# A change to a kernel

A Trainium2 kernel in Tile. Each change is traced through the code before it is run; then its result is given, and at the end why.

## The inputs

From the reference program:

~~~python
D_MODEL = 1024
BATCH = 1
SEQ = 128
DEPTH = 2
DEC_BATCH = 1
DEC_SEQ = 512
PAST_LEN = 128
GRID_W = 64
N_AH_LAYERS = (DEPTH + 1) // 2
N_ML_LAYERS = DEPTH // 2
A_HEADS = 4
A_KV_HEADS = 2
A_GROUP = A_HEADS // A_KV_HEADS
A_HEAD_DIM = 128
A_Q = A_HEADS * A_HEAD_DIM
A_KV = A_KV_HEADS * A_HEAD_DIM
Q_BLOCK = 128
ROPE_THETA = 10000.0
HY_CH = D_MODEL // 2
HY_BANDS = 8
HY_EMB = 1 + 2 * HY_BANDS
HY_W = 64
HY_TARGET = 1e-2
HY_FAST_PCT = 0.3
HY_SLOW_PCT = 1.5
HY_MAX_DECAY = math.log(HY_TARGET) / HY_FAST_PCT
HY_MIN_DECAY = math.log(HY_TARGET) / HY_SLOW_PCT
AH_IN = A_Q + 2 * A_KV + 3 * HY_CH
AH_OUT = A_Q + HY_CH
ML_HEADS = 8
ML_HEAD_DIM = D_MODEL // ML_HEADS
ML_W = ML_HEADS * ML_HEAD_DIM
ML_IN = 4 * ML_W + 4 * ML_HEADS
ML_CHUNK = 64
D_FF = 2816
NORM_EPS = 1e-6
NEG_BIG = -1e30
kernel_name = 'hybrid_diffusion_step'
~~~

The reference program's inputs, by name, type and shape:

~~~text
x_prompt: float32 [1, 128, 1024]
x_sample: float32 [1, 512, 1024]
cache_attn_k: float32 [1, 1, 128, 2, 128]
cache_attn_v: float32 [1, 1, 128, 2, 128]
state_mlstm_C: float32 [1, 1, 2, 8, 128, 128]
state_mlstm_n: float32 [1, 1, 2, 8, 128]
state_mlstm_m: float32 [1, 1, 2, 8]
c: float32 [1, 1024]
c_ctx: float32 [1024]
w_mod: float32 [2, 1024, 6144]
b_mod: float32 [2, 6144]
norm_mix_pre: float32 [2, 1024]
norm_mix_post: float32 [2, 1024]
norm_ffn_pre: float32 [2, 1024]
norm_ffn_post: float32 [2, 1024]
ffn_w_up: float32 [2, 1024, 5632]
ffn_conv_w: float32 [2, 3, 5632]
ffn_conv_b: float32 [2, 5632]
ffn_w_down: float32 [2, 2816, 1024]
ah_w_in: float32 [1, 1024, 2560]
ah_w_out: float32 [1, 1024, 1024]
attn_q_norm: float32 [1, 128]
attn_k_norm: float32 [1, 128]
hy_conv_w: float32 [1, 3, 1536]
hy_conv_b: float32 [1, 1536]
hy_w1: float32 [1, 17, 64]
hy_b1: float32 [1, 64]
hy_w2: float32 [1, 64, 64]
hy_b2: float32 [1, 64]
hy_w3: float32 [1, 64, 1024]
hy_b3: float32 [1, 1024]
hy_sin_freq: float32 [1, 2, 64]
hy_skip: float32 [1, 512]
ml_w_in: float32 [1, 1024, 4128]
ml_b_gates: float32 [1, 32]
ml_conv_w: float32 [1, 3, 2048]
ml_conv_b: float32 [1, 2048]
ml_head_norm: float32 [1, 1024]
ml_w_out: float32 [1, 1024, 1024]
~~~

## The kernel

This version passes the check below. Parts that the changes do not touch are left out, as marked.

~~~python
import math
from contextlib import ExitStack
import numpy as np
import concourse.bass as bass
import concourse.tile as tile
from concourse import mybir
from concourse._compat import with_exitstack
F32 = mybir.dt.float32
FR = mybir.dt.float32r
I32 = mybir.dt.int32
BF = mybir.dt.bfloat16
AF = mybir.ActivationFunctionType
ALU = mybir.AluOpType
AX = mybir.AxisListType
P = 128
D = 1024
KT = D // P
LS, LP = 512, 128
T = LS + LP
NTT = T // P
FF = 2816
NJ = FF // P
CUT = 384
HALVES = ((0, 1, 2), (3, 4))
EPS = 1e-6
DH = 128
# ... lines 27 to 29 left out
HE = 17
HW = 64
# ... lines 32 to 44 left out
    VEC[_name] = (_n, _n + _w)
    _n += _w
NV = _n
# ... lines 48 to 56 stand in the diff
    TIGHT = 4000.0
    def __init__(self):
        self.t = dict.fromkeys(("PE", "DVE", "ACT", "POOL", "SP"), 0.0)
        self.wrote = {}
        self.last = {}
        self.sides = []
        self.ready = set()
        self.cap = {"mm": 3, "aux": 2}
# ... lines 65 to 70 stand in the diff
    @property
    def clock(self):
        return self.t["PE"]
    @property
    def urgent(self):
        return any(s[5] for s in self.sides)
# ... lines 77 to 81 left out
        for st, n in d[1:]:
# ... lines 83 to 87 left out
    def avail(self, aps):
        t = 0.0
        for ap in aps:
            nm, bl = self.blocks(ap)
            w = self.wrote.get(nm)
# ... lines 93 to 112 stand in the diff
            for q in bl:
                w[q] = f
        for o in list(outs) + list(ins):
            x = self.last.get(o.name)
            if x is None or x[0] < f:
                self.last[o.name] = (f, eng)
        self.fin = max(self.fin, f)
    def side_after(self, *aps):
        self.after = self.avail(aps)
    def side_free(self, ap):
        self.after = self.last[ap.name][0]
    def spawn(self, gen, after=(), low=0.0, lead=None, urgent=False):
        t = max(self.clock, self.avail(after))
        self.sides.append([t, gen, (), low, self.LEAD if lead is None else lead, urgent])
# ... lines 127 to 134 left out
    def step(self, s):
        keep, self.fin = self.fin, 0.0
        s[2] = ()
        try:
            d = next(s[1])
        except StopIteration:
            self.sides = [x for x in self.sides if x is not s]
            self.fin = keep
            return
        s[0] = max(self.fin, s[0])
        if self.after is not None:
            s[0], self.after = max(self.clock, self.after), None
        if isinstance(d, (list, str)):
            s[2] = d
        elif d is not None:
            s[0] = self.clock + d
        self.fin = keep
    def pump(self):
        while True:
# ... lines 154 to 158 left out
            else:
                spare = self.TIGHT if self.urgent else self.SPARE
# ... lines 161 to 170 left out
        assert w is not None, [(x[1].__name__, x[2]) for x in self.sides]
        self.step(self.sides[n])
    def until(self, t):
        self.pump()
        while True:
            w, n = self.first()
            if w is None or w >= max(t, self.clock):
                return
            self.step(self.sides[n])
    def need(self, keys):
        for k in keys:
            while k not in self.ready:
                self.advance()
# ... lines 184 to 190 left out
    def got(self, kind, ap):
# ... lines 192 to 194 left out
        self.last[ap.name] = (t, "")
    def gave(self, kind, ap):
        self.slots[kind].append(self.last[ap.name][0])
# ... lines 198 to 217 stand in the diff
            r = f(*args, **kw)
            isap = lambda a: hasattr(a, "free_size")
            aps = [a for a in args if isap(a)]
            ins = aps[1:] + [a for k, a in kw.items() if isap(a) and k != "accum_out"]
            outs = aps[:1] + [a for k, a in kw.items() if k == "accum_out"]
            if op == "dma_start":
# ... lines 224 to 231 stand in the diff
                    for q in bl:
# ... lines 233 to 246 stand in the diff
        self.vector, self.scalar = Lane(od, nc.vector, "DVE"), Lane(od, nc.scalar, "ACT")
        self.gpsimd, self.sync = Lane(od, nc.gpsimd, "POOL"), Lane(od, nc.sync, "SP")
@with_exitstack
def hybrid_step(ctx: ExitStack, tc: tile.TileContext, A: dict, O: dict):
    od = Order()
# ... lines 252 to 254 left out
    wp = ctx.enter_context(tc.tile_pool(name="wp", bufs=3))
    rw = ctx.enter_context(tc.tile_pool(name="rw", bufs=3))
    mw = ctx.enter_context(tc.tile_pool(name="mw", bufs=2))
# ... lines 258 to 262 left out
    def const(shape, name, src=None, dt=F32):
# ... lines 264 to 267 left out
    def page(name, dt=F32):
        return pp.tile([P, 648], dt, tag="pg", name=name)
    def row(name, dt=F32):
        return rp.tile([P, D], dt, tag="row", name=name)
# ... lines 272 to 277 left out
    def aux(name):
        t = auxp.tile([P, 512], F32, tag="aux", name=name)
        od.got("aux", t)
        return t
    def MM(out, lhsT, rhs, start=True, stop=True):
        r = nc.tensor.matmul(out, lhsT, rhs, start=start, stop=stop)
# ... lines 284 to 295 stand in the diff
    nc.vector.memset(ones, 1.0)
    ones1 = const([P, 1], "ones1")
    onesr = const([P, P], "onesr", dt=FR)
    nc.scalar.copy(onesr, ones)
# ... lines 300 to 302 left out
    def split(h, l, src, eng=None, copy=nc.scalar.copy):
        copy(h, src)
        (eng or nc.vector).tensor_tensor(l, src, h.bitcast(F32), op=ALU.subtract)
    def rsqrt(ss, n, scale, name, eps=EPS, v=None):
# ... lines 307 to 317 left out
        return y
    SPLIT3 = ((0, 0), (1, 0), (0, 1))
# ... lines 320 to 328 stand in the diff
                yield
    def fm_task(src, act, name, evac, needs=()):
        def run(w):
            od.need(needs)
# ... lines 333 to 337 left out
            od.gave("mm", ps)
        return Task(run, src)
    def fm_head(specs, act, needs_a, needs_b):
        n_ = len(specs)
        specs = specs[3:] + specs[:3]
# ... lines 343 to 360 stand in the diff
                    pl = st[m][:, 512:1024]
                else:
# ... lines 363 to 369 stand in the diff
                if not own:
                    od.gave("aux", pl)
                left[m] -= 1
                if not left[m]:
                    od.gave("mm", st[m])
                if held and not RB:
                    release()
            return Task(run, None if n >= n_ - 3 else specs[n][0])
        back = list(range(max(0, n_ - 3), n_)) + list(range(max(0, n_ - 3)))
        return [early(n) for n in range(n_)] + [late(n) for n in back]
# ... lines 380 to 388 stand in the diff
        st = []
        def take(n):
            def run(w):
                st.append(w)
                yield
            return Task(run, specs[n][0], hold=True)
        def all_(_):
# ... lines 396 to 399 left out
            for k in range(KT):
                od.need([("k", k)])
                for n in range(3):
# ... lines 403 to 406 left out
                    if k == KT - 1:
                        if n < RB0:
                            release()
                        specs[n][2]([(ps[n][:, P : P + T], 0, T)])
                        od.gave("mm", ps[n])
                        if n >= RB0:
# ... lines 413 to 444 stand in the diff
                        yield
                        return
                    for i in tiles:
                        if n == 0 and apart(i):
                            pss[i] = []
# ... lines 450 to 455 left out
                        if n == nk - 1 and apart(i):
                            for c in range(2):
                                for m in range(nk - keep, nk):
                                    step(m, i, (c,))
                            release()
                            finish(dict((x, pss[x]) for x in tiles), tiles)
                            continue
# ... lines 463 to 488 stand in the diff
        w = lambda t: V(wname, t * nm + m)
        for ps, c0, c1 in parts:
            nc.scalar.activation(z[:, c0:c1], ps, AF.Identity, bias=V(bname, m), scale=w(1))
        for ps, c0, c1 in parts:
            for a, b in ((0, LS), (LS, T)):
# ... lines 494 to 504 left out
    def mod_shift(l, s, pt, bias):
# ... lines 506 to 509 left out
        src = m if bias else pt3
# ... lines 511 to 523 left out
        while len(early["tiles"]) < min(n, len(early["blocks"])):
            q = len(early["tiles"])
# ... lines 526 to 528 left out
            early["tiles"].append(t)
    def mod_early(l, s, whole):
        st = {}
# ... lines 532 to 536 left out
        def finish():
            r = st["r"]
            yield
            yield "aux"
            pt = aux(f"modt{l}{s}")
            for k in range(KT):
                MM(pt[:, 2 * k : 2 * k + 2], r[0 : nr + 1, k * P : (k + 1) * P], V("comb", nr - 2, 2, 0, nr + 1))
            mod_shift(l, s, pt, False)
        def make(n, k):
            src = A["w_mod"][l, k * 256 : (k + 1) * 256, s * D + n * 512 : s * D + n * 512 + 512]
            src = src.rearrange("(j p) c -> p j c", p=P)
# ... lines 548 to 550 left out
            def run(w):
# ... lines 552 to 555 left out
                parts, c = ([early["tiles"][q]], sc) if whole else (w, scr)
# ... lines 557 to 572 left out
    def mod_section(l, s):
        def finish():
            yield
            if s not in (2, 5) and (l, s) in NOFOLD:
                yield "aux"
                pt = aux(f"modt{l}{s}")
                for k in range(KT):
                    for g in range(2):
                        MM(pt[:, 2 * k + g : 2 * k + g + 1], acc[g][:, k * P : (k + 1) * P], ones[:, 0:1])
                mod_shift(l, s, pt, True)
                return
            if s not in (2, 5):
                t, a, b = mw.tile([P, D], F32, tag="mw", name=f"modf{l}{s}"), slice(0, 64), slice(64, P)
                nc.sync.dma_start(t[a, :], acc[0][b, :])
                nc.sync.dma_start(t[b, :], acc[1][a, :])
                yield
                nc.vector.tensor_tensor(t[a, :], t[a, :], acc[0][a, :], op=ALU.add)
# ... lines 590 to 595 stand in the diff
                    MM(pt[:, 2 * k : 2 * k + 2], t[:, k * P : (k + 1) * P], V("half", 0, 2))
                mod_shift(l, s, pt, True)
                return
            for g in range(2):
                t = row(f"gate{l}{s}{g}")
                h = mw.tile([P, D], FR, tag="mw", name=f"moda{l}{s}{g}")
                low = mw.tile([P, D], FR, tag="mw", name=f"modb{l}{s}{g}")
                split(h, low, acc[g])
                od.side_after(low)
                for n in range(2):
                    c = slice(n * 512, n * 512 + 512)
                    yield "aux"
                    pb = aux(f"modp{l}{s}{g}{n}")
                    MM(pb, onesr, h[:, c], True, False)
                    MM(pb, onesr, low[:, c], False, True)
                    nc.vector.tensor_tensor(t[:, c], pb, gain[:, c], op=ALU.mult)
                    od.gave("aux", pb)
                mods[l, s, g] = t
            od.ready.add(("mod", l, s))
        def load(k):
            w = mw.tile([P, D], F32, tag="mw", name=f"mw{l}{s}{k}")
# ... lines 617 to 623 left out
        elif (l, s) not in WHOLE:
            prod = [(row(f"modp{l}{s}"), slice(0, D))]
        if s in (2, 5):
            bias = [page(f"modc{l}{s}{n}") for n in range(2)]
# ... lines 628 to 631 left out
            src = A["post_mix" if s == 2 else "post_ffn"][l : l + 1, :]
# ... lines 633 to 655 left out
        od.side_after(*acc)
        yield
        yield from finish()
    PAGES = ((0, 3), (0, 4))
    WHOLE = ()
# ... lines 661 to 666 stand in the diff
            yield from mod_section(l, s)
    SLACK0 = 4000.0
# ... lines 669 to 672 left out
    def spawn_mods(slack, *sections, keys=()):
        def run(_):
# ... lines 675 to 683 stand in the diff
            od.side_after(xs[i])
            yield
# ... lines 686 to 725 stand in the diff
        for j, i in enumerate(tiles):
            od.side_after(xs[i])
            yield
            nc.scalar.activation(junk, xs[i], AF.Square, accum_out=ss[:, j : j + 1])
        yield
        r = rsqrt(ss, len(tiles), 1.0 / D, f"x{tiles[0]}")
# ... lines 732 to 745 left out
    def first_mod(xT, act):
        yield [("xT", i) for i in range(NTT)] + [("mod", 0, 0), ("mod", 0, 1)]
        sh, gs = mods[0, 0], mods[0, 1]
        act = act()
        for k in range(KT):
            y = xT[k]
            nc.vector.tensor_scalar(y[:, 0:LS], y[:, 0:LS], gs[:, k, 0:1], sh[:, k, 0:1], op0=ALU.mult, op1=ALU.add)
            nc.scalar.activation(y[:, LS:T], y[:, LS:T], AF.Identity, bias=sh[:, k, 1:2], scale=gs[:, k, 1:2])
            split(act[k][0][:, 0:T], act[k][1][:, 0:T], y[:, 0:T], nc.gpsimd if k % 3 == 2 else nc.vector)
            od.ready.add(("k", k))
            yield 0
# ... lines 757 to 763 stand in the diff
        yield [("mod", l, s)] + [("mod", 1, 4)] * (l == 0 and s == 5)
        junk = page(name + "j").bitcast(BF)[:, 0:D]
        if WARM and tiles[0] == 0 and nxt is not None:
# ... lines 767 to 774 stand in the diff
            yield 0
        od.side_after(ss)
        yield
        r = rsqrt(ss, n, 1.0 / D, name)
        for j, i in enumerate(tiles):
            nc.vector.scalar_tensor_tensor(xs[i], t[i], r[:, j : j + 1], xs[i], op0=ALU.mult, op1=ALU.add)
            yield 0
            if nxt is None:
# ... lines 783 to 789 stand in the diff
        ti, tj = row("lti"), row("ltj")
        junk = page("lj").bitcast(BF)[:, 0:D]
        yield [("mod", l, 5)]
        H = [slice(0, 512), slice(512, 1024)]
        gi, gj = (mods[l, 5, 0 if x < 4 else 1] for x in tiles)
        nc.scalar.activation(junk, pss[i], AF.Square, accum_out=ss[:, 0:1])
        nc.vector.tensor_tensor(ti, pss[i], gi, op=ALU.mult)
# ... lines 797 to 823 left out
        nc.vector.tensor_scalar(x, ps, V(bname, 0, 1, 0, HW), V(fname, 0, 1, 0, HW), op0=ALU.add, op1=ALU.mult)
# ... lines 825 to 830 left out
    def block(b):
        if b == 4:
            return slice(LS, T)
        t0 = (b // 2) + 2 * P * (b % 2)
        return slice(t0, t0 + 2 * P - 1, 2)
    hy = {}
    def forward(ft, src_c, src_s, cols, C, S, name):
        n = cols.stop - cols.start
        for comp, src, dst in ((0, src_c, C), (1, src_s, S)):
            one = n <= 256
# ... lines 841 to 858 left out
    def filters():
        z, w = hy["z"], hy["w"]
        hh = [page(f"hyh{n}") for n in range(2)]
        nc.gpsimd.memset(hh[1][HW:P, :T], 0.0)
        nc.gpsimd.memset(hh[1][HW : HW + 1, :T], 1.0)
        src, wt = z[:HE], w[:HE, 0:HW]
# ... lines 865 to 884 left out
        ps = mm(f"hyf{b}")
# ... lines 886 to 903 left out
    G = []
# ... lines 905 to 912 left out
        ps = mm("gpp")
# ... lines 914 to 927 left out
    vx, vt, yv, mix = {}, {}, {}, {}
# ... lines 929 to 950 left out
        ps = aux(f"iy{i}")
# ... lines 952 to 963 left out
        ps = aux(f"iz{i}")
# ... lines 965 to 976 left out
        cols = slice(hf * 256, hf * 256 + 256)
# ... lines 978 to 980 left out
        ps = aux(f"vpp{hf}")
# ... lines 982 to 1023 left out
    at = {}
# ... lines 1025 to 1069 left out
        tk = slice(i * P, (i + 1) * P)
# ... lines 1071 to 1080 left out
    scale = DH ** -0.5
    def scores(kv, i, a):
        h, nm = 2 * kv + a, f"{2 * kv + a}{i}"
        tk = slice(i * P, (i + 1) * P)
        nk = 5 if i < 4 else 1
        ps = mm(f"s{nm}")
# ... lines 1087 to 1097 left out
        nc.scalar.activation(p, s, AF.Exp, bias=mx, scale=scale, accum_out=su)
        od.gave("mm", ps)
        return p, su, rr
    def attend():
        order = [(0, i) for i in range(4)] + [(1, 0), (1, 1), (0, 4), (1, 2), (1, 3), (1, 4)]
        units = [(kv, i, a) for kv, i in order for a in range(2)]
        pth, seen = {}, {}
        def transposed(u, p):
            kv, i, a = u
            nk = 5 if i < 4 else 1
# ... lines 1108 to 1113 left out
        def values(u):
            kv, i, a = u
            nk = 5 if i < 4 else 1
            h, tk = 2 * kv + a, slice(i * P, (i + 1) * P)
# ... lines 1118 to 1129 left out
        def unit(n, u):
            kv, i, a = u
            nk = 5 if i < 4 else 1
# ... lines 1133 to 1145 left out
        for n, u in enumerate(units):
            od.spawn(unit(n, u), lead=ALEAD)
    ATN = 17
    MXN = 5
    def out_proj(mix, wname, order, l, nxt, xs, halves, name):
        r = []
# ... lines 1152 to 1166 stand in the diff
        return [(tag, l, i) for i in tiles]
    DEFER = 1
    WARM = 1
    def up_specs(l, act, hid):
        specs = []
        st = {}
# ... lines 1173 to 1190 left out
            specs.append((A["w_up"][l, NJ + j], f"u{l}{j}", value(j)))
        return specs
    NPRE, PREH = 5, 5
# ... lines 1194 to 1200 stand in the diff
            c0, c1 = HALVES[g][0] * P, HALVES[g][-1] * P + P
            hh, hl = page(f"hh{l}{k}{g}", FR), page(f"hl{l}{k}{g}", FR)
            split(hh[:, 0 : c1 - c0], hl[:, 0 : c1 - c0], hid[k][:, c0:c1])
            cur[g, k] = hh, hl
        for t in tm_tasks(
                lambda k, i, g: [x[:, (i - HALVES[g][0]) * P : (i - HALVES[g][0]) * P + P] for x in cur[g, k]],
# ... lines 1207 to 1225 stand in the diff
    ml = {}
    def gates(parts):
        gi, gf = page("gi")[:R, :T], page("gf")[:R, :T]
        for pg, c0, c1 in parts:
            nc.scalar.activation(gi[:, c0:c1], pg[0:R], AF.Identity, bias=V("gb", 0, 1, 0, R))
            nc.scalar.activation(gf[:, c0:c1], pg[64 : 64 + R], AF.Identity, bias=V("gb", 0, 1, 64, 64 + R))
        od.spawn(gate_chain(gi, gf))
    def gate_chain(gi, gf):
# ... lines 1234 to 1243 left out
        nc.scalar.activation(t1, t1, AF.Exp, scale=-1.0)
        nc.scalar.activation(t1, t1, AF.Ln, bias=1.0)
# ... lines 1246 to 1248 left out
        for rows, d in ((f8, lambda ap: ap), (b8, lambda ap: ap[:, ::-1])):
# ... lines 1250 to 1272 left out
        nc.scalar.activation(em, m_, AF.Exp, scale=-1.0)
# ... lines 1274 to 1302 left out
        ps = aux("wsp")
        MM(ps[:, 0:80], ones[:R, :], wsd.rearrange("p d h c -> p (d h c)"))
        wsb = cst.tile([P, 2, 8, 5], F32, tag="wsb", name="wsb")
        nc.scalar.copy(wsb.rearrange("p d h c -> p (d h c)"), ps[:, 0:80])
        od.gave("aux", ps)
        ml.update(mhl=mhl, sel=sel, col=col, wsb=wsb)
# ... lines 1309 to 1315 stand in the diff
        def silu2(m, key, name):
            def f(ps):
                z = conv(ps, "mw", "mb", m, 16, "z" + name)
# ... lines 1319 to 1363 left out
    def direction(h, d, q, v1, kw, ssb, cb, hs, co):
# ... lines 1365 to 1368 left out
        lhs = bc(sel[:, g : g + 1], [104, P])
# ... lines 1370 to 1394 left out
        ps = mm(f"it{nm}")
# ... lines 1396 to 1408 left out
        ps = mm(f"in{nm}")
# ... lines 1410 to 1437 left out
    def head_mix(h):
# ... lines 1439 to 1446 left out
        ps = mm(f"kT{h}")
        for c in range(5):
            TR(ps[:, c * P : (c + 1) * P], k[:, c * P : (c + 1) * P])
        kw = []
# ... lines 1451 to 1458 left out
        ps = mm(f"ST{h}")
# ... lines 1460 to 1479 left out
        ps = mm(f"hT{h}")
# ... lines 1481 to 1492 left out
    def u_spec(m):
        def f(ps):
            z = conv(ps, "hw", "hb", m, 12, f"zh{m}")
            zz[m] = z
            if m >= 8:
                od.spawn(gated_value(m - 8, zz.pop(m - 4), zz.pop(m)), lead=HLEAD)
                if m == 8:
                    od.spawn(hyena_rest(), lead=HLEAD)
            elif m < 4:
                od.spawn(hy_out(m, zz.pop(m)), lead=OLEAD)
        return (A["w_u"][m], f"u{m}", f)
    def hyena_rest():
# ... lines 1505 to 1511 stand in the diff
    BLEAD = 2500.0
    FLEAD = 1750.0
# ... lines 1514 to 1534 left out
    xs = [None] * NTT
# ... lines 1536 to 1545 left out
    tasks.append(spawn_mods(SLACK2, (1, 0), (1, 1), (0, 5), (1, 3), (1, 4), keys=[("hid", 0, J0)]))
# ... lines 1547 to 1551 left out
    tasks.append(Task(consts1))
    hsp = [(A["w_gate"], "gates", gates)] + [value_specs(h) for h in range(NMH - VLAG)]
    hs3 = [head_specs(h) for h in range(NMH)]
    hu = []
    for h in range(NMH + LAG):
# ... lines 1557 to 1563 stand in the diff
    ts.insert(8, spawn_mods(SLACK3, (1, 2), keys=act_keys("am", 1, range(NTT))))
    tasks += ts
    act3 = Lazy("a3")
    tasks += out_proj(mix1, "w_out1", list(range(8)), 1, act3, xs, HALVES, "o1")
# ... lines 1568 to 1571 left out
    tasks.append(Task(fin_n))
    tasks.append(spawn_mods(SLACK4, (1, 5), keys=[("hid", 1, J1)]))
    tasks += ffn(1, act3, None, xs)
# ... lines 1575 to 1581 stand in the diff
            t = wt_tasks[state["dma"]]
            t.raw = rw.tile([P, 1024], F32, tag="raw", name=f"wr{state['dma']}")
            three = len(t.src.shape) == 3
            if state["dma"] >= 3:
                od.dma = max(od.dma, od.last[wt_tasks[state["dma"] - 3].raw.name][0])
            nc.sync.dma_start(t.raw.rearrange("p (j c) -> p j c", j=2) if three else t.raw, t.src)
            state["dma"] += 1
# ... lines 1589 to 1595 stand in the diff
                od.need(t.keys)
            elif q > n + ahead or not all(k in od.ready for k in t.keys):
                return done
# ... lines 1599 to 1621 stand in the diff
    od.idle = lambda: prefetch(9)
    def load_x0(tiles):
        for i in tiles:
            nc.sync.dma_start(xa[i], A["x"][i * P : (i + 1) * P, :])
    xa = [row(f"xa{i}") for i in range(NTT)]
# ... lines 1627 to 1663 left out
def _consts():
# ... lines 1665 to 1698 left out
    for b in range(4):
        t0 = (b // 2) + 2 * P * (b % 2)
# ... lines 1701 to 1703 left out
    row = np.repeat(np.arange(LS // 64), 64).astype(np.float32)
# ... lines 1705 to 1719 left out
def _layout(i):
    f = np.float32
    A = _consts()
# ... lines 1723 to 1726 left out
    def cols(v):
        return v.reshape(-1, P).T
# ... lines 1729 to 1795 left out
def kernel(**inputs):
# ... lines 1797 to 1800 left out
    A = {k: nc.dram_tensor(f"in_{k}", a.shape, mybir.dt.from_np(a.dtype), kind="ExternalInput").ap()
# ... lines 1802 to 1816 left out
~~~

## The check

Each version is built for the chip and then run in the instruction-level simulator with its race detector on. The run must end, and the outputs must be finite and agree with the reference within bounds. A version can fail by a data race, a semaphore race, a deadlock, NaN or inf, wrong values, a read of memory that it has not written, or a refusal by the build. The simulator fills memory that was never written with NaN and refuses most reads of bytes that still belong to an earlier tile. Tile gives a tile its slot at its first write; tiles of one tag take their slots in the order in which the code first writes them, while other ready work may be reordered; a deadlock over slots is found when the kernel is built.

## Change 1, to the kernel above

~~~diff
--- before.py
+++ after.py
@@ -48,9 +48,9 @@
 def bc(ap, shape):
     return ap.broadcast_to(list(shape))
 class Order:
-    LAT = 125.0
+    WAKE = {"PE": 55.0, "DVE": 40.0, "ACT": 40.0, "POOL": 80.0}
     TICK = 10240.0 / 3
-    WARM = 1275.0
+    WARM = 1300.0
     LEAD = 2500.0
     SPARE = 8000.0
     GUARD = 0.0
@@ -65,6 +65,7 @@
         self.slots = {k: [0.0] * n for k, n in self.cap.items()}
         self.fin = 0.0
         self.ticks = {}
+        self.port = {"DVE": 0.0, "POOL": 0.0}
         self.after = None
         self.dma = 0.0
         self.idle = lambda: False
@@ -93,20 +94,25 @@
             if w:
                 t = max([t] + [w[q] for q in bl if q in w])
         return t
-    def issue(self, eng, cost, outs, ins, lat=0.0, rows=1.0):
-        t = max(self.t[eng], self.avail(ins) + self.LAT)
+    def issue(self, eng, cost, outs, ins, lat=0.0, act=0.0, shared=False):
+        t = self.avail(ins)
         for o in outs + [i for i in ins if str(i.space) == bass.MemoryType.PSUM]:
             x = self.last.get(o.name)
             if x is not None and x[1] != eng:
-                t = max(t, x[0] + self.LAT)
+                t = max(t, x[0])
+        t = max(self.t[eng], t + self.WAKE.get(eng, 0.0))
+        if shared:
+            t = max(t, self.port["POOL" if eng == "DVE" else "DVE"])
         if eng == "PE":
             q = int(t // self.TICK)
-            self.ticks[q] = self.ticks.get(q, 0.0) + cost * rows
+            self.ticks[q] = self.ticks.get(q, 0.0) + act
             if self.ticks.get(q - 1, 0.0) < self.WARM:
                 cost *= 2
         e = t + cost
         self.t[eng] = e
         f = e + lat
+        if shared:
+            self.port[eng] = f
         for o in outs:
             nm, bl = self.blocks(o)
             w = self.wrote.setdefault(nm, {})
@@ -198,20 +204,26 @@
 class Lane:
     def __init__(self, od, engine, key):
         self.od, self.engine, self.key = od, engine, key
-    def cost(self, op, outs, ins):
+    def cost(self, op, outs, ins, accum):
+        big = max(outs + ins, key=lambda a: a.free_size())
         n = 1
-        for d in max(outs + ins, key=lambda a: a.free_size()).shape[1:]:
+        for d in big.shape[1:]:
             n *= d
-        psum = any(str(a.space) == bass.MemoryType.PSUM for a in outs + ins)
+        one = lambda a: a.free_size() == 1 and n > 1
+        wide = [a for a in ins if not one(a)]
+        ptrs = len(ins) - len(wide)
+        psum = any(str(a.space) == bass.MemoryType.PSUM for a in wide)
+        near = [a for a in wide if str(a.space) != bass.MemoryType.PSUM]
         if self.key == "DVE":
-            if op in ("tensor_scalar", "tensor_copy") and not psum:
-                return 0.52 * n + 70 + (60 if len(ins) > 1 else 0)
-            return 1.04 * n + (130 if psum else 70)
+            fast = op in ("tensor_scalar", "tensor_copy") and not psum and str(outs[0].space) != bass.MemoryType.PSUM
+            d = (0.52 if fast else 1.04) * n + 150 + 62 * ptrs
+            return (d + 25, 0, False) if op in ("tensor_reduce", "reciprocal") else (d - 85, 85, fast or len(near) > 1)
         if self.key == "ACT":
-            return 0.833 * n + 95 + (145 if len(ins) > 1 else 0)
+            d = 0.833 * n + (170 if psum else 195) + 90 * ptrs
+            return (d + 60, 0, False) if accum else (d - 95, 95, False)
         if op == "tensor_tensor":
-            return 2.3 * n + 25
-        return 1.05 * n + 25
+            return 2.16 * n + 100, 70, True
+        return 1.0 * n + 15, 70, op != "memset"
     def __getattr__(self, op):
         f = getattr(self.engine, op)
         def call(*args, **kw):
@@ -224,8 +236,8 @@
                 t = self.od.t
                 n = outs[0].nbytes()
                 self.od.issue("SP", 70.0, [], [])
-                self.od.dma = max(self.od.dma, self.od.t["SP"], self.od.avail(ins)) + n / 400.0
-                f_ = self.od.dma + 2000.0
+                self.od.dma = max(self.od.dma, self.od.t["SP"], self.od.avail(ins)) + n / 300.0
+                f_ = self.od.dma + 1900.0
                 for o in outs:
                     nm, bl = self.od.blocks(o)
                     w = self.od.wrote.setdefault(nm, {})
@@ -233,14 +245,15 @@
                         w[q] = f_
                 self.od.fin = max(self.od.fin, f_)
                 return r
-            self.od.issue(self.key, self.cost(op, outs, ins), outs, ins)
+            occ, lat, shared = self.cost(op, outs, ins, "accum_out" in kw)
+            self.od.issue(self.key, occ, outs, ins, lat, shared=shared)
             return r
         self.__dict__[op] = call
         return call
 class Task:
-    def __init__(self, run, src=None, prep=None, hold=False, keys=(), spare=False):
+    def __init__(self, run, src=None, prep=None, hold=False, keys=(), away=False):
         self.run, self.src, self.prep, self.hold, self.keys = run, src, prep, hold, keys
-        self.spare, self.w = spare, None
+        self.away, self.w = away, None
 class Bunch:
     def __init__(self, nc, od):
         self.tensor = nc.tensor
@@ -284,12 +297,15 @@
         n = 1
         for d in rhs.shape[1:]:
             n *= d
-        t = max(107.0, n / 2.4 + 2.5)
-        t = t if rhs.dtype == FR else max(214.0, 4 * n / 2.4 + 5.0)
-        od.issue("PE", t, [out], [lhsT, rhs], 100.0, lhsT.shape[0] / P)
+        k = lhsT.shape[0] / P
+        if rhs.dtype == FR:
+            od.issue("PE", max(57.0, 0.4453 * n + 4.0), [out], [lhsT, rhs], 162.0, n / 2.4 * k)
+        else:
+            od.issue("PE", 2 * max(112.0, n / 1.2 + 4.0), [out], [lhsT, rhs], 165.0, n / 0.6 * k)
     def TR(out, in_, idn=None):
         r = nc.tensor.transpose(out, in_, ident if idn is None else idn)
-        od.issue("PE", 107.0, [out], [in_], 100.0)
+        n = in_.shape[0]
+        od.issue("PE", max(60.0, n / 1.2 + 2.5), [out], [in_], 165.0, n / 1.2)
     vec = const([P, NV], "vec", A["vec"])
     ident = const([P, P], "ident", A["ident"])
     ones = const([P, P], "ones")
@@ -320,9 +336,12 @@
     def mm3(out, lhs, rhs, first=True, last=True):
         for q, (a, b) in enumerate(SPLIT3):
             MM(out, lhs[a], rhs[b], first and q == 0, last and q == 2)
-    def fm_part(out, w, act, c0, c1):
+    def fm_part(out, w, act, c0, c1, needs=None):
         for k in range(KT):
-            if k % 2 == 0:
+            if needs is not None:
+                od.need([(*needs, k)])
+                od.until(od.avail([x[:, k * P : (k + 1) * P] for x in w] + [x[:, c0:c1] for x in act[k]]))
+            elif k % 2 == 0:
                 od.until(od.avail([x[:, k * P : (k + 2) * P] for x in w] + [x[:, c0:c1] for x in act[k] + act[k + 1]]))
             mm3(out, [x[:, k * P : (k + 1) * P] for x in w], [x[:, c0:c1] for x in act[k]], k == 0, k == KT - 1)
             if k % 2:
@@ -343,18 +362,16 @@
         st, left = {}, {}
         def early(n):
             def run(w):
-                od.need(needs_a)
                 if n % 2 == 0:
                     od.take("mm")
                     st[n] = mm(specs[n][1])
                     left[n] = min(2, n_ - n)
                 st[n, "w"] = w
                 o = n % 2 * 512
-                yield from fm_part(st[n - n % 2][:, o : o + CUT], w, act, 0, CUT)
+                yield from fm_part(st[n - n % 2][:, o : o + CUT], w, act, 0, CUT, needs_a if n == 0 else None)
             return Task(run, specs[n][0], hold=n >= n_ - 3)
         def late(n):
             def run(w):
-                od.need(needs_b)
                 m, o = n - n % 2, n % 2 * 512
                 own = OWN and n == n_ - 1 and not o
                 if own:
@@ -363,7 +380,8 @@
                     od.take("aux")
                     pl = aux(specs[n][1] + "l")
                 held = w is None
-                yield from fm_part(pl[:, 0 : T - CUT], st[n, "w"] if held else w, act, CUT, T)
+                yield from fm_part(pl[:, 0 : T - CUT], st[n, "w"] if held else w, act, CUT, T,
+                                   needs_b if n == back[0] else None)
                 if held and RB:
                     release()
                 specs[n][2]([(st[m][:, o : o + CUT], 0, CUT), (pl[:, 0 : T - CUT], CUT, T)])
@@ -380,9 +398,6 @@
     RB = 1
     ROY = 3
     BYB = 3
-    MORE = 0
-    SUBO = ()
-    SUBF = ()
     RB0 = 1
     OWN = 1
     def fm_first(specs, act):
@@ -413,32 +428,38 @@
                             release()
                     yield
         return [take(n) for n in range(3)] + [Task(all_)]
-    def tm_tasks(lhs, src, nk, groups, name, finish, prep=None, needs=lambda k, g: (), single=False, tail=False, own=None, subs=(), more=()):
-        out, held = [], {}
-        KEEP = KEEP_ + bool(more)
+    def tm_tasks(lhs, src, nk, groups, name, finish, prep=None, needs=lambda k, g: (), single=False, tail=False, own=None, stay=(), whole=False):
+        out, held, away = [], {}, set()
+        def cols(w, c):
+            return w[c] if isinstance(w, list) else w[:, c * 512 : c * 512 + 512]
+        def flat(w):
+            return [x for y in w for x in (y if isinstance(y, list) else [y])]
         def group(g, order):
             tiles, pss = groups[g], {}
             last = g == len(groups) - 1
             keep = KEEPL if last else KEEP
-            def step(n, i, cols=(0, 1)):
+            def step(n, i, halves=(0, 1)):
                 k = order[n]
                 w, a = held[k], lhs(k, i, g)
-                od.until(od.avail(list(w) + list(a)))
+                od.until(od.avail(flat(w) + list(a)))
                 for q, (x, y) in enumerate(SPLIT3):
-                    for c in cols:
+                    for c in halves:
                         s = slice(c * 512, c * 512 + 512)
-                        MM(pss[i][c] if apart(i) else pss[i][:, s], a[x], w[y][:, s],
+                        MM(pss[i][c] if apart(i) else pss[i][:, s], a[x], cols(w[y], c),
                            n == 0 and q == 0, n == nk - 1 and q == 2)
             def apart(i):
                 return tail and last and i == tiles[-1]
             def make(n):
                 k = order[n]
-                old = g > 0 and n < KEEP
+                old = g > 0 and (n < KEEP or k in away)
+                mine = g == 0 and n in stay
+                if mine:
+                    away.add(k)
                 def run(w):
                     od.need(needs(k, g))
                     if not old:
                         held[k] = w
-                    if n == nk - 1 and not last and prep is not None:
+                    if n == nk - 1 and not last and prep is not None and not whole:
                         for m in range(nk - 1, nk - 1 - KEEP, -1):
                             prep(order[m], g + 1)
                     if nk - keep <= n < nk - 1:
@@ -463,26 +484,26 @@
                         for m in range(nk - keep, nk) if n == nk - 1 else (n,):
                             step(m, i)
                             if last and n == nk - 1 and i == tiles[-1]:
-                                release()
+                                release(order[m] in away)
+                                od.ready.add((name, "used", m))
                             yield
                         if n == nk - 1 and single:
                             finish(pss[i], i)
-                        elif n == nk - 1:
-                            for sub in subs or [tiles]:
-                                if i == sub[-1]:
-                                    finish({x: pss[x] for x in sub}, sub)
+                        elif n == nk - 1 and i == tiles[-1]:
+                            finish(pss, tiles)
                     if old:
-                        release(bool(more) and n == KEEP - 1)
-                spare = bool(more) and g == 0 and n == nk - KEEP
-                return Task(run, None if old else src(k), prep=None if prep is None or old else (lambda: prep(k, g)),
-                            keys=list((own or needs)(k, g)) + list(more) * spare, hold=n >= nk - keep, spare=spare)
+                        release(k in away)
+                    if last and n < nk - 1:
+                        od.ready.add((name, "used", n))
+                return Task(run, None if old else src(k), prep=None if prep is None or old or g and whole else (lambda: prep(k, g)),
+                            keys=list((own or needs)(k, g)), hold=n >= nk - keep or mine, away=mine)
             return [make(n) for n in range(nk)]
         order = list(range(nk))
         for g in range(len(groups)):
             out.append(group(g, order))
             order = order[: -KEEP - 1 : -1] + order[: nk - KEEP]
         return out
-    KEEP_ = 3
+    KEEP = 3
     KEEPL = 2
     def conv(parts, wname, bname, m, nm, name):
         z = page(name)
@@ -590,6 +611,7 @@
                 FOLD.tensor_tensor(t[b, :], t[b, :], acc[1][b, :], op=ALU.add)
                 od.side_after(t)
                 yield
+                yield FOLDED
                 yield "aux"
                 pt = aux(f"modt{l}{s}")
                 for k in range(KT):
@@ -661,6 +683,7 @@
     NOFOLD = ((0, 3), (0, 4))
     EARLY = 1
     FOLD = nc.gpsimd
+    FOLDED = 8000.0
     def mod_chain(sections, keys):
         yield list(keys)
         for l, s in sections:
@@ -675,9 +698,7 @@
             od.spawn(mod_chain(sections, keys), low=slack)
             yield
         return Task(run)
-    def new_act(name):
-        return [(page(f"{name}h{k}", FR), page(f"{name}l{k}", FR)) for k in range(KT)]
-    def pre_norm(xs, tiles, l, s, act, name, key, xn):
+    def pre_norm(xs, tiles, l, s, act, name, key, xn, pages):
         n = len(tiles)
         ss = small(name + "ss", n)
         for j, i in enumerate(tiles):
@@ -686,40 +707,41 @@
             nc.scalar.activation(xn[i], xs[i], AF.Square, accum_out=ss[:, j : j + 1])
         yield
         r = rsqrt(ss, n, 1.0 / D, name)
-        for j, i in enumerate(tiles):
-            if j % 2:
-                nc.vector.tensor_scalar(xn[i], xs[i], r[:, j : j + 1], None, op0=ALU.mult)
-            else:
-                nc.scalar.mul(xn[i], xs[i], r[:, j : j + 1])
-            yield 0
+        for c in (slice(0, 512), slice(512, D)):
+            for j, i in enumerate(tiles):
+                if j % 2:
+                    nc.scalar.mul(xn[i][:, c], xs[i][:, c], r[:, j : j + 1])
+                else:
+                    nc.vector.tensor_scalar(xn[i][:, c], xs[i][:, c], r[:, j : j + 1], None, op0=ALU.mult)
         yield [("mod", l, s), ("mod", l, s + 1)]
         sh, gs = mods[l, s], mods[l, s + 1]
+        t0 = tiles[0] * P
+        runs = [(max(a, t0), min(b, t0 + n * P), g) for a, b, g in ((0, LS, 0), (LS, T, 1))]
+        od.side_after(*[xn[i][:, 0:512] for i in tiles])
+        yield
+        for k in range(KT):
+            yield "aux"
+            ps = aux(f"{name}t{k}")
+            for j, i in enumerate(tiles):
+                TR(ps[:, j * P : (j + 1) * P], xn[i][:, k * P : (k + 1) * P])
+            if pages is not None and tiles[0] == 0 and k >= FREE:
+                yield [(pages, "used", min(KT - 1, k - FREE + 3))]
+            h, low = act[k]
+            y = page(f"{name}y{k}")[:, 0 : n * P]
+            for a, b, g in runs:
+                if a < b and k % 2 == 0:
+                    nc.vector.tensor_scalar(y[:, a - t0 : b - t0], ps[:, a - t0 : b - t0], gs[:, k, g : g + 1],
+                                            sh[:, k, g : g + 1], op0=ALU.mult, op1=ALU.add)
+                elif a < b:
+                    nc.scalar.activation(y[:, a - t0 : b - t0], ps[:, a - t0 : b - t0], AF.Identity,
+                                         bias=sh[:, k, g : g + 1], scale=gs[:, k, g : g + 1])
+            od.gave("aux", ps)
+            c = slice(t0, t0 + n * P)
+            split(h[:, c], low[:, c], y, nc.gpsimd if k % 2 else nc.vector,
+                  nc.vector.tensor_copy if k % 2 else nc.scalar.copy)
+            od.ready.add((key, l, tiles[0], k))
+            yield 0
         for i in tiles:
-            g = 0 if i < 4 else 1
-            tk = slice(i * P, (i + 1) * P)
-            od.side_after(xn[i])
-            for b in range(2):
-                yield "aux"
-                ps = aux(f"{name}t{i}{b}")
-                for q in range(4):
-                    k = 4 * b + q
-                    TR(ps[:, q * P : (q + 1) * P], xn[i][:, k * P : (k + 1) * P])
-                y = page(f"{name}y{i}{b}")
-                for q in range(4):
-                    k = 4 * b + q
-                    t = slice(q * P, (q + 1) * P)
-                    if (b == 0 if BYB & 1 else q < 2):
-                        nc.vector.tensor_scalar(y[:, t], ps[:, t], gs[:, k, g : g + 1], sh[:, k, g : g + 1],
-                                                op0=ALU.mult, op1=ALU.add)
-                    else:
-                        nc.scalar.activation(y[:, t], ps[:, t], AF.Identity, bias=sh[:, k, g : g + 1],
-                                             scale=gs[:, k, g : g + 1])
-                od.gave("aux", ps)
-                for q in range(4):
-                    k = 4 * b + q
-                    split(act[k][0][:, tk], act[k][1][:, tk], y[:, q * P : (q + 1) * P], nc.gpsimd,
-                          nc.vector.tensor_copy if (b == (BYB >> 2) if BYB & 2 else q < 2) else nc.scalar.copy)
-                yield 0
             od.ready.add((key, l, i))
     def first_norm(xs, xT, tiles, junk):
         ss = small(f"x{tiles[0]}ss", len(tiles))
@@ -757,7 +779,9 @@
         for i in range(NTT):
             od.ready.add(("am", 0, i))
     ROWS = 4
-    def boundary(pss, tiles, l, s, xs, nxt, name, key):
+    FREE = 3
+    STAY = ((0, 1, 2, 3, 4), (2, 3, 4))
+    def boundary(pss, tiles, l, s, xs, nxt, name, key, pages=None):
         n = len(tiles)
         ss = small(name + "ss", n)
         t = {}
@@ -767,8 +791,9 @@
             nc.scalar.activation(ones1, ones[:, 0:1], AF.Gelu if s == 2 else AF.Exp)
         for j, i in enumerate(tiles):
             if nxt is not None and i >= ROWS:
-                yield [(key, l + (s == 5), i - ROWS)]
-            t[i] = row(f"{name}t{i}")
+                t[i] = mw.tile([P, D], F32, tag="mw", name=f"{name}t{i}")
+            else:
+                t[i] = row(f"{name}t{i}")
             nc.scalar.activation(junk, pss[i], AF.Square, accum_out=ss[:, j : j + 1])
             nc.vector.tensor_tensor(t[i], pss[i], mods[l, s, 0 if i < 4 else 1], op=ALU.mult)
             od.gave("mm", pss[i])
@@ -783,7 +808,7 @@
                 nc.sync.dma_start(O["y"][i * P : (i + 1) * P, :], xs[i])
         if nxt is None:
             return
-        yield from pre_norm(xs, tiles, l + (s == 5), 3 if s == 2 else 0, nxt, name + "n", key, t)
+        yield from pre_norm(xs, tiles, l + (s == 5), 3 if s == 2 else 0, nxt, name + "n", key, t, pages)
     def finish_last(pss, tiles, l, xs):
         i, j = tiles
         ss, v = small("lss", 3), small("lv", 2)
@@ -1152,15 +1177,16 @@
         key = lambda k: ("mix", l, order[k]) if l else ("mix", order[k])
         cur = {}
         def prep(k, g):
-            c0, c1 = halves[g][0] * P, halves[g][-1] * P + P
-            hh, hl = page(f"{name}h{k}{g}", FR), page(f"{name}l{k}{g}", FR)
-            split(hh[:, 0 : c1 - c0], hl[:, 0 : c1 - c0], mix[order[k]][:, c0:c1])
-            cur[g, k] = hh, hl
+            hh, hl = page(f"{name}h{k}", FR), page(f"{name}l{k}", FR)
+            split(hh[:, 0:T], hl[:, 0:T], mix[order[k]][:, 0:T])
+            cur[k] = hh, hl
         for t in tm_tasks(
-                lambda k, i, g: [x[:, (i - halves[g][0]) * P : (i - halves[g][0]) * P + P] for x in cur[g, k]],
+                lambda k, i, g: [x[:, i * P : (i + 1) * P] for x in cur[k]],
                 lambda k: A[wname][order[k] * P : (order[k] + 1) * P, :], KT, halves, name,
-                lambda ps, t: od.spawn(boundary(ps, t, l, 2, xs, nxt(), f"{name}p{t[0]}", "af"), lead=BLEAD, urgent=True),
-                prep=prep, needs=lambda k, g: [key(q) for q in range(KT)], subs=SUBO, more=[("mod", l, 2)] if MORE >> l & 1 else (), own=lambda k, g: [key(k), ("mix", 1, MXN) if l else ("at", ATN)]):
+                lambda ps, t: od.spawn(boundary(ps, t, l, 2, xs, nxt, f"{name}p{t[0]}", "af", name),
+                                       lead=BLEAD, urgent=True),
+                prep=prep, needs=lambda k, g: [key(q) for q in range(KT)], stay=STAY[l], whole=True,
+                own=lambda k, g: [key(k), ("mix", 1, MXN) if l else ("at", ATN)]):
             r += t
         return r
     def act_keys(tag, l, tiles):
@@ -1194,7 +1220,7 @@
     def ffn(l, act, nxt, xs):
         hid, cur = {}, {}
         specs = up_specs(l, act, hid)
-        ka, kb = act_keys("af", l, HALVES[0]), act_keys("af", l, HALVES[1])
+        ka, kb = (("af", l, h[0]) for h in HALVES)
         ts = fm_head(specs[:NPRE], act, ka, kb)
         ts += [fm_task(s, act, n, f) for s, n, f in specs[NPRE:]]
         def prep(k, g):
@@ -1207,19 +1233,19 @@
                 lambda k: A["w_down"][l, k * P : (k + 1) * P, :], NJ, HALVES, f"dn{l}",
                 lambda ps, t: od.spawn(
                     finish_last(ps, t, l, xs) if l == 1 and t == HALVES[1]
-                    else boundary(ps, t, l, 5, xs, nxt and nxt(), f"f{l}p{t[0]}", "am"), lead=FLEAD, urgent=True),
-                prep=prep, tail=l == 1, subs=SUBF if l == 0 else SUBF[:-1] + HALVES[1:] if SUBF else ()):
+                    else boundary(ps, t, l, 5, xs, nxt, f"f{l}p{t[0]}", "am"), lead=FLEAD, urgent=True),
+                prep=prep, tail=l == 1):
             ts += t
         return ts
     class Lazy:
         def __init__(self, name):
-            self.name, self.t = name, None
+            self.name, self.t = name, {}
         def __call__(self):
-            if self.t is None:
-                self.t = new_act(self.name)
-            return self.t
+            return [self[k] for k in range(KT)]
         def __getitem__(self, k):
-            return self()[k]
+            if k not in self.t:
+                self.t[k] = page(f"{self.name}h{k}", FR), page(f"{self.name}l{k}", FR)
+            return self.t[k]
     R = 40
     c5 = lambda ap: ap.rearrange("p (c t) -> p c t", c=5)
     kscale = DH ** -0.5
@@ -1309,7 +1335,8 @@
         od.ready.add("gates")
     mix1 = {}
     hp = {}
-    LAG, VLAG = 2, 3
+    LAG = 3
+    VLAG = 2
     SIL = 3
     SILEAD = 2500.0
     def head_specs(h):
@@ -1505,7 +1532,7 @@
         for hf in range(2):
             yield from long_conv(hf)
     HLEAD = 5000.0
-    J0 = 5
+    J0 = 1
     J1 = 1
     QLEAD = 2750.0
     ALEAD = 6000.0
@@ -1557,7 +1584,7 @@
         hu += [(h, x) for x in hs3[h][:2]] if h < NMH else []
         hu += [(0, value_specs(NMH - VLAG + h))] if h < VLAG else []
         hu += [(h, hs3[h - LAG][2])] if h >= LAG else []
-    ka, kb = act_keys("am", 1, HALVES[0]), act_keys("am", 1, HALVES[1])
+    ka, kb = (("am", 1, h[0]) for h in HALVES)
     ts = fm_head(hsp[:PREH], act2, ka, kb)
     ts += [fm_task(src, act2, n, f) for src, n, f in hsp[PREH:]]
     ts += [fm_task(src, act2, n, f, [("hs", h - 2)] if 1 < h < NMH else ()) for h, (src, n, f) in hu]
@@ -1575,7 +1602,6 @@
     wt_tasks = [t for t in tasks if t.src is not None]
     state = {"dma": 0, "split": 0, "live": 3, "raws": 3}
     NEXT, BUFS = 1, 3
-    POOLX = 0.0
     AWAY = 0.0
     def issue(n):
         while state["dma"] < min(n, len(wt_tasks)):
@@ -1589,7 +1615,7 @@
     def prefetch(ahead=NEXT):
         n = state["cur"]
         done = False
-        while state["split"] < len(wt_tasks) and (state["live"] < BUFS or wt_tasks[state["split"]].spare):
+        while state["split"] < len(wt_tasks) and (state["live"] < BUFS or wt_tasks[state["split"]].away):
             q = state["split"]
             t = wt_tasks[q]
             if q <= n:
@@ -1599,23 +1625,24 @@
             issue(q + 1)
             if q > n and od.avail([t.raw]) > od.clock + AWAY:
                 return done
-            pool, tag = (mw, ("mw", "mw")) if t.spare else (wp, ("wh", "wl"))
-            h, l = (pool.tile([P, 1024], FR, tag=tag[c], name=f"w{'hl'[c]}{q}") for c in range(2))
-            at = max(od.t["ACT"], od.avail([t.raw])) + 950.0
-            slow = not od.urgent or max(od.t["POOL"], at) + POOLX > max(od.t["DVE"], at)
-            split(h, l, t.raw, nc.vector if slow else nc.gpsimd)
-            t.w = (h, l)
+            if t.away:
+                t.w = [[page(f"w{x}{q}{c}", FR)[:, 0:512] for c in range(2)] for x in "hl"]
+                for c in range(2):
+                    split(t.w[0][c], t.w[1][c], t.raw[:, c * 512 : c * 512 + 512])
+            else:
+                t.w = [wp.tile([P, 1024], FR, tag=f"w{x}", name=f"w{x}{q}") for x in "hl"]
+                split(*t.w, t.raw)
             if t.prep is not None:
                 t.prep()
-            state["live"] += not t.spare
+            state["live"] += not t.away
             state["split"] += 1
             issue(state["split"] + state["raws"])
             done = True
             if ahead > NEXT:
                 return done
         return done
-    def release(spare=False):
-        state["live"] -= not spare
+    def release(away=False):
+        state["live"] -= not away
         issue(state["split"] + state["raws"])
         prefetch()
     state["cur"] = -1
~~~

### Trace

1. The diff, hunk by hunk.
- `Order`, `Lane.cost`, `MM`, `TR`: the timing estimates (`WAKE`, `port`, latencies). They only steer emission order.
- `Task`: `spare` becomes `away`.
- `fm_part`, `fm_head`: readiness per k, tested after `od.take`.
- `tm_tasks`: `stay`, `whole`, weights held as halves, `"used"` keys; `more` and `subs` go.
- `mod_section`: `yield FOLDED`.
- `pre_norm`: rewritten k-major; tags `pg` and `aux`.
- `boundary`: t[4] moves from `row` to `mw`.
- `out_proj`: one split page pair per k over all T. `Lazy`: pages made per k.
- `LAG` 3, `VLAG` 2, `J0` 1.
- `prefetch`: away weights in four `pg` pages each.

2. Do the new estimates affect memory? `od.issue` only advances counters; the real instruction is already issued in `r = f(*args, **kw)`. `shared` is true only for DVE and POOL keys, which `port` holds. The values passed to `issue` in `MM` and `TR` line up with `lat, act`. The legality of each single instruction is untouched.

3. `fm_head`: are the keys produced under the names awaited? `ka` is `("af", l, 0)` and `fm_part` needs `("af", l, 0, k)`; `pre_norm` adds `(key, l, tiles[0], k)`, with tiles[0] = 0 or 3. For layer 1, `("am", 1, 0, k)` matches `l + (s == 5)` = 1. Early 0 waits for all eight k, so early 1 to 4 may run bare; `back` is [2,3,4,0,1], so late(2) waits for group 1.

4. Taking a PSUM slot before waiting: can this lock? late(2) takes one of two `aux` slots, then waits for group 1's k. `pre_norm` takes one `aux` at a time and gives it back after the affine, so the other slot serves it. Its `"used"` wait while holding `aux` applies only for `tiles[0] == 0`, and the awaited down-stream work is output-projection matmuls, which use `mm` tiles. early(0) takes one `mm` of three while group 1 holds two; group 0's tiles were given up in `boundary` before its norm. early(2) needs group 1's `od.gave("mm", ...)`, which does not depend on early(2). No cycle appears.

5. `pre_norm` bounds. Group 0: t0 = 0, n = 3, runs (0,384,g0) and an empty (512,384). Group 1: t0 = 384, runs (384,512,g0) and (512,640,g1). `ps` uses 384 of 512 columns, and `y` the same offsets. `h[:, c]` covers 0:384, then 384:640, so all T = 640 columns are written before the late pass. The affine reads PSUM on VectorE or ScalarE, and GpSimd subtracts only SBUF operands, which agrees with the Trainium skill's PSUM page: GpSimd cannot reach PSUM. `xn` is written in two halves that cover 1024 columns before the transposes, whose dependencies Tile tracks.

6. `tm_tasks` weights. Layer 0, group 0: n = 0..4 are `mine`, so away = {0..4}; n = 5..7 are held in `wp` (three slots). Group 1's order is [7,6,5,0,1,2,3,4]; n = 0..2 are old by KEEP, n = 3..7 by away. Layer 1: away = {2,3,4}; n = 3,4 (k = 0,1) load afresh. Does `cols` choose properly? A normal `t.w` is [h, l], so `w[y]` is a tile and is sliced; an away `t.w[y]` is a list of two 512-wide halves. Both give 512 columns. `flat` handles both.

7. Live counts. At group 1's n = 7, the loop calls `release(order[m] in away)` for positions 6 and 7 and `if old` calls it again for 7. Is one decremented twice? Layer 0 and layer 1 both have k = 3,4 there, which are away, so nothing is decremented. Positions 0 to 2 release the three `wp` weights once each.

8. `"used"` keys: k ≥ 3 waits for `min(7, k)`. Positions 0..5 add theirs at the end of `run`; 6 returns early and is added with 7 in the last loop. `name` passed as `pages` is the name given to `tm_tasks`. All keys are produced, and group 1 allocates no `pg` pages, so the waits end.

9. Do the `pg` pages fit? The output projection of layer 0 keeps 16 split pages plus 5·4 = 20 weight pages, 36 in all, until group 1's matmuls. `pp`'s bufs stand on an omitted line, so the total cannot be formed. The feed-forward of the passing code keeps `hid` for 22 k beside 16 activation pages, 38, if `hid` is in pages; its allocation is omitted. For the output projection, new activation pages written before the old are read may have to wait: group 1's matmuls read nothing later in the tag, and from k = 3 on the `"used"` gate holds the pages behind the matmuls of the position it names.

10. `whole` prep reads `mix[order[k]][:, 0:T]` at the own key. Are columns 384:640 written then? `needs` uses the same keys, and the old group-1 split stood behind the same `needs` and `own` keys, so the key likely stands for the entire tile; its producer line is omitted. `cur[k]` is set only for g = 0 and read by both groups.

11. t[4] in `mw` (two slots): can modulation work sit behind it? A gate section writes `h` and `low`, needing both slots. For l = 0, s = 5 the boundary waits for `("mod", 1, 4)`, the end of that chain, and (1,2) waits for every `am` key, hence after t[4]'s transposes. The chain at `("hid", 0, J0)` needs a late pass, itself after group 1's norm. For l = 0, s = 2, (0,3) and (0,4) are in `NOFOLD`, with one-slot loads, so the second slot suffices. This closes too.

12. `LAG` 3: head h needs `("hs", h-2)`, while its third spec is emitted at h+1. In the passing code that spec also came after head h's first two, so the key cannot depend on it. Values 6 and 7 arrive at h = 0, 1, before their use. One more head's pages are held; the pool line is omitted.

13. Weighing: no race, no unwritten read and no illegal operand was found. The riskiest access is the 20 away pages beside 16 split pages, with a slot deadlock as the only serious threat; group 1's allocation-free matmuls and the `"used"` gate close it as far as printed lines show. The forecast is a pass.

Verdict before the run: it passes the check (chance of passing: 73 in 100).

### Result

The version passed the check. It also gave the right result on a Trainium2 chip.

## Why change 1 passed

A near version was refused by the build:

~~~text
AssertionError: [('boundary', [('o1', 'used', 3)]), ('mod_chain', [('hid', 1, 1)])]
  line 355, in run: yield from fm_part(st[n - n % 2][:, o : o + CUT], w, act, 0, CUT, needs_a if n == 0 else None)
  line 326, in fm_part: od.need([(*needs, k)])
  line 183, in need: self.advance()
  line 171, in advance: assert w is not None, [(x[1].__name__, x[2]) for x in self.sides]
~~~

From that version to this one (the hunks that bear on the fault; 16 others are left out):

~~~diff
--- before.py
+++ after.py
@@ -478,4 +494,5 @@
                     if old:
                         release(k in away)
+                    if last and n < nk - 1:
                         od.ready.add((name, "used", n))
                 return Task(run, None if old else src(k), prep=None if prep is None or old or g and whole else (lambda: prep(k, g)),
@@ -759,5 +780,5 @@
             od.ready.add(("am", 0, i))
     ROWS = 4
-    FREE = 2
+    FREE = 3
     STAY = ((0, 1, 2, 3, 4), (2, 3, 4))
     def boundary(pss, tiles, l, s, xs, nxt, name, key, pages=None):
~~~

The riskiest new wait is in `pre_norm`: `yield [(pages, "used", min(KT - 1, k - FREE + 3))]`. Every `("o1", "used", n)` it names has to be produced, or the norm never adds `("af", 1, 0, k)` and `early(0)` stays in `od.need([(*needs, k)])`.

The rule is in the code: `need` advances side generators until the key is in `ready`, and asserts when none can move. The message shows that state: `boundary` waits for `('o1', 'used', 3)`, and `mod_chain` waits for work that comes later.

In the near version, `od.ready.add((name, "used", n))` stood under `if old:`. For `o1`, `STAY[1]` is `(2, 3, 4)` and group 1's order is [7, 6, 5, 0, 1, 2, 3, 4]. Positions 3 and 4 carry k = 0 and 1, loaded afresh, so `old` is false and keys 3 and 4 were never added. With `FREE = 2`, k = 2 already asks for key 3. Layer 0 keeps k = 0 to 4, so all its later positions are old, and only `o1` stops.

Here the add stands under `if last and n < nk - 1:`. Positions 0 to 5 add their keys whether old or fresh. Position 6 returns early, and the loop at position 7 adds 6 and 7. With `FREE = 3` the keys asked for are 3 to 7, all produced.

The trace in hindsight. Step 8 decided it: it followed the keys by position, 0 to 5 at the end of `run` and 6 and 7 in the last loop, after step 6 had found that layer 1 reloads k = 0 and 1 at positions 3 and 4. Those are the positions whose keys the near version lost.

Steps 9, 10 and 12 leaned on left-out lines: the `pg` buffer count, the producer of the mix keys, and the pages held under `LAG`. Step 11 leaned in part on the left-out mod loads. The run settles that these shapes build without a slot deadlock and give right values, and the chip result agrees; it does not show how much `pg` space remains.

To carry over. When a new wait names a key per loop position, list the positions that add it for every configuration, fresh-loaded ones included, and check that the add is not nested under a branch that some awaited positions skip, unless another add covers those.
